# A change to a kernel

A Trainium2 kernel in Tile. Each change is traced through the code before it is run; then its result is given, and at the end why.

## The inputs

From the reference program:

~~~python
D_MODEL = 1024
BATCH = 1
SEQ = 512
DEPTH = 1
N_MEM = 256
RMS_EPS = 1e-6
GN_EPS = 1e-5
ATT_HEADS = 8
ATT_HEAD_DIM = 64
ATT_WIDTH = ATT_HEADS * ATT_HEAD_DIM
ROT_DIM = ATT_HEAD_DIM // 4
ROPE_THETA = 500000.0
DILATED_PATTERNS = ((128, 1), (512, 4), (2048, 16))
RET_HEADS = 4
RET_HEAD_DIM = 128
RET_WIDTH = RET_HEADS * RET_HEAD_DIM
RET_CHUNK = 128
RET_ROPE_THETA = 10000.0
MIX_WIDTH = ATT_WIDTH + RET_WIDTH
IN_PROJ_WIDTH = 3 * ATT_WIDTH + 4 * RET_WIDTH
XATT_HEADS = 4
XATT_HEAD_DIM = D_MODEL // XATT_HEADS
FFN_HIDDEN = -(-(8 * D_MODEL) // (3 * 256)) * 256
kernel_name = "hymba_dilated_retention_hybrid_layer"
_drawn_inputs = setup_inputs
def setup_inputs(seed: int = 0) -> dict:
    key = jax.random.key(seed)
    ks = jax.random.split(key, 20)
    def w(k, shape, fan_in):
        return jax.random.normal(k, shape, jnp.float32) * (fan_in ** -0.5)
    def gain(k, n):
        return 1.0 + 0.05 * jax.random.normal(k, (DEPTH, n), jnp.float32)
    return {
        "x": jax.random.normal(ks[0], (BATCH, SEQ, D_MODEL), jnp.float32),
        "mem": jax.random.normal(ks[1], (BATCH, N_MEM, D_MODEL), jnp.float32),
        "pre_mix_g": gain(ks[2], D_MODEL),
        "post_mix_g": gain(ks[3], D_MODEL),
        "w_in": w(ks[4], (DEPTH, D_MODEL, IN_PROJ_WIDTH), D_MODEL),
        "attn_gn_g": gain(ks[5], ATT_WIDTH),
        "ret_gn_g": gain(ks[6], RET_WIDTH),
        "w_out": w(ks[7], (DEPTH, MIX_WIDTH, D_MODEL), MIX_WIDTH),
        "pre_mem_g": gain(ks[8], D_MODEL),
        "post_mem_g": gain(ks[9], D_MODEL),
        "mem_norm_g": gain(ks[10], D_MODEL),
        "w_q_mem": w(ks[11], (DEPTH, D_MODEL, D_MODEL), D_MODEL),
        "w_kv_mem": w(ks[12], (DEPTH, D_MODEL, 2 * D_MODEL), D_MODEL),
        "w_o_mem": w(ks[13], (DEPTH, D_MODEL, D_MODEL), D_MODEL),
        "pre_ffn_g": gain(ks[14], D_MODEL),
        "post_ffn_g": gain(ks[15], D_MODEL),
        "w_gate_up": w(ks[16], (DEPTH, D_MODEL, 2 * FFN_HIDDEN), D_MODEL),
        "w_down": w(ks[17], (DEPTH, FFN_HIDDEN, D_MODEL), FFN_HIDDEN),
    }
def setup_inputs(seed=0):
    import zlib
    import numpy as np
    out = dict(_drawn_inputs(seed))
    spreads = {}
    factors = {'ret_gn_g': 2.731}
    for name, (base, spread) in spreads.items():
        noise = np.random.default_rng([zlib.crc32(name.encode()), seed]).standard_normal(out[name].shape)
        drawn = base * np.exp(spread * noise) if base else spread * noise
        out[name] = __import__('jax').numpy.asarray(drawn.astype(out[name].dtype))
    for name, factor in factors.items():
        out[name] = (out[name] * factor).astype(out[name].dtype)
    return out
~~~

## The kernel

This version passes the check below.

~~~python
import math
from contextlib import ExitStack
import numpy as np
import concourse.bass as bass
import concourse.tile as tile
from concourse import mybir
from concourse.masks import make_identity
from concourse._compat import with_exitstack
F32 = mybir.dt.float32
F32R = mybir.dt.float32r
BF16 = mybir.dt.bfloat16
I32 = mybir.dt.int32
AF = mybir.ActivationFunctionType
ALU = mybir.AluOpType
AX = mybir.AxisListType
P = 128
D = 1024
S = 512
NM = 256
KT = D // P
TB = S // P
AH, AD = 8, 64
RH, RD = 4, 128
ROT = 16
XH, XD = 4, 256
FF = 2816
FT = FF // P
EPS = 1e-6
GN_EPS = 1e-5
PATTERNS = ((128, 1), (512, 4), (2048, 16))
NEG = -1.0e30
@with_exitstack
def hybrid_layer(ctx, tc, t, out):
    nc = tc.nc
    cp = ctx.enter_context(tc.tile_pool(name="cp", bufs=1))
    up = ctx.enter_context(tc.tile_pool(name="up", bufs=21))
    rawp = ctx.enter_context(tc.tile_pool(name="rawp", bufs=2))
    wk = ctx.enter_context(tc.tile_pool(name="wk", bufs=4))
    sm = ctx.enter_context(tc.tile_pool(name="sm", bufs=4))
    psp = ctx.enter_context(tc.tile_pool(name="psp", bufs=8, space=bass.MemoryType.PSUM))
    cnt = [0]
    def uname(p):
        cnt[0] += 1
        return f"{p}{cnt[0]}"
    def bank(name):
        return psp.tile([P, 512], F32, tag="ps", name=uname(name))
    def unit(name, dt=F32):
        return up.tile([P, 2048], dt, tag="u", name=uname(name))
    def pair(name):
        return unit(name + "h", F32R), unit(name + "l", F32R)
    def work(name):
        return wk.tile([P, 512], F32, tag="w2k", name=uname(name))
    def row(name):
        return wk.tile([P, D], F32, tag="w4k", name=uname(name), bufs=2)
    def junk():
        return wk.tile([P, D], BF16, tag="junk", name=uname("junk"), bufs=1)
    def small(shape, name):
        big = math.prod(shape[1:]) > 8
        return sm.tile(shape, F32, tag="big" if big else "tiny", name=uname(name), bufs=2 if big else 32)
    def cut(pr, *idx):
        return pr[0][idx], pr[1][idx]
    def part(pr, c0, n):
        return pr[0][:, c0:c0 + n], pr[1][:, c0:c0 + n]
    def mm3(o, sta, mov, start, stop):
        (sh, sl), (mh, ml) = sta, mov
        nc.tensor.matmul(o, lhsT=sh, rhs=mh, start=start, stop=False)
        nc.tensor.matmul(o, lhsT=sh, rhs=ml, start=False, stop=False)
        nc.tensor.matmul(o, lhsT=sl, rhs=mh, start=False, stop=stop)
    def split(src, hi, lo, scale=None):
        if scale is None:
            nc.scalar.copy(hi, src)
            nc.vector.tensor_sub(lo, src, hi.bitcast(F32))
        else:
            nc.scalar.mul(hi, src, scale)
            nc.vector.scalar_tensor_tensor(lo, src, scale, hi.bitcast(F32), op0=ALU.mult, op1=ALU.subtract)
    chunks = [(name, i) for name, idx in (
        ("w_in", range(14)), ("w_kv", range(8)), ("w_out", (2, 3, 0, 1)), ("w_q", range(4)), ("w_o", range(4)),
        ("w_gu", range(FT)), ("w_dn", range(FT // 2))) for i in idx]
    loaded = {}
    def load(pieces=1, swap=False):
        key = chunks.pop(0)
        src = t[key[0]][key[1]]
        raw = rawp.tile([P, 2048], F32, tag="raw", name=uname("raw"))
        w = pair("w")
        n = 2048 // pieces
        for i in range(pieces):
            c = slice(i * n, (i + 1) * n)
            nc.sync.dma_start(raw[:, c], src[:, c])
        n = 2048 // max(2, pieces)
        for i in range(max(2, pieces)):
            c = slice(i * n, (i + 1) * n)
            if swap and i == 0:
                nc.vector.tensor_copy(w[0][:, c], raw[:, c])
                nc.vector.tensor_sub(w[1][:, c], raw[:, c], w[0][:, c].bitcast(F32))
            else:
                split(raw[:, c], w[0][:, c], w[1][:, c])
        loaded[key] = w
    def take(name, i, ahead=2):
        while (name, i) not in loaded:
            load()
        while chunks and len(loaded) - 1 < ahead:
            load()
        return loaded.pop((name, i))
    def ahead(name, i):
        while (name, i) in chunks:
            load()
    def rsqrt(v, n, name, e=None):
        e = e or nc.vector
        y = small([P, n], name + "y")
        w = small([P, n], name + "w")
        if n == 1:
            nv = small([P, 1], name + "n")
            e.tensor_scalar(y.bitcast(I32), v.bitcast(I32), -0.5, 1597463007.0, op0=ALU.mult, op1=ALU.add)
            e.tensor_scalar_mul(nv, v, -0.5)
            for _ in range(3):
                e.tensor_scalar(w, y, y, nv, op0=ALU.mult, op1=ALU.mult)
                e.tensor_scalar(y, w, 1.5, y, op0=ALU.add, op1=ALU.mult)
            return y
        nc.vector.tensor_scalar(y.bitcast(I32), v.bitcast(I32), -0.5, 1597463007.0, op0=ALU.mult, op1=ALU.add)
        for _ in range(3):
            nc.vector.tensor_mul(w, y, y)
            nc.vector.scalar_tensor_tensor(w, w, -0.5, v, op0=ALU.mult, op1=ALU.mult)
            nc.vector.scalar_tensor_tensor(y, w, 1.5, y, op0=ALU.add, op1=ALU.mult)
        return y
    def row_rstd(rows, n, width, name, eps=EPS, e=None):
        ss = small([P, n], name + "s")
        for i, r in enumerate(rows):
            nc.scalar.activation(junk()[:, :width], r, AF.Square, accum_out=ss[:, i:i + 1])
        v = small([P, n], name + "v")
        (e or nc.vector).tensor_scalar(v, ss, 1.0 / width, eps, op0=ALU.mult, op1=ALU.add)
        return rsqrt(v, n, name, e)
    def load_rows(name):
        x = [unit("x") for _ in range(2)]
        for i in range(2):
            nc.sync.dma_start(x[i].rearrange("p (b d) -> p b d", b=2),
                              t["x"][i * 256:(i + 1) * 256, :].rearrange("(b p) d -> p b d", p=P))
        return [x[b // 2][:, (b % 2) * D:(b % 2 + 1) * D] for b in range(TB)]
    def load_gain(name):
        g = wk.tile([P, D], F32, tag="g", name=uname("g"), bufs=2)
        src = t[name]
        nc.sync.dma_start(g, bass.AP(tensor=src.tensor, offset=src.offset, ap=[[0, P], [1, D]]))
        return g
    def bcast_row(col, n, dst):
        ps = bank("bc")
        for b in range(n):
            dg = wk.tile([P, P], F32, tag="diag", name=uname("diag"), bufs=1)
            nc.vector.tensor_scalar_mul(dg, ident, col[:, b:b + 1])
            nc.tensor.matmul(ps[:, b * P:(b + 1) * P], lhsT=ones, rhs=dg, start=True, stop=True)
        nc.vector.tensor_copy(dst, ps[:, :n * P])
    gT = cp.tile([P, 3, KT], F32, name="gT")
    nc.scalar.dma_start(gT, t["gT"])
    hT = [pair("hT") for _ in range(2)]
    def hx(k, c0, n):
        return part(hT[k // 4], (k % 4) * S + c0, n)
    def load_xT(k, between=None):
        raw = work("xraw")
        nc.sync.dma_start(raw, t["xT"][:, k, :])
        if between:
            between()
        split(raw, *hx(k, 0, S), gT[:, 0, k:k + 1])
    ident = cp.tile([P, P], F32, name="ident")
    ones = cp.tile([P, P], F32, name="ones")
    nc.gpsimd.memset(ones, 1.0)
    make_identity(nc, ident)
    nc.scalar.mul(junk()[:, :1], ones[:, :1], ones[:, :1])
    load_xT(0, lambda: load(4, True))
    load_xT(1)
    load_xT(2)
    load_xT(3)
    load(2)
    for k in range(4, KT):
        load_xT(k)
    load()
    x = load_rows("x")
    load()
    w_rqk = [take("w_in", i, 0) for i in range(4)]
    rope = unit("rope").rearrange("p (c s) -> p c s", c=4)
    nc.sync.dma_start(rope, t["rope"])
    warm = bank("warm")
    for _ in range(10):
        nc.tensor.matmul(warm[:, :P], lhsT=ones, rhs=ones, start=True, stop=True)
    rqT, rkT = unit("rqT"), unit("rkT")
    pss = [bank("rqk") for _ in range(8)]
    def rqk(f, k):
        w = w_rqk[k // 2]
        mm3(pss[f], part(w, (k % 2) * D + f * P, P), hx(k, 0, S), k == 0, k == KT - 1)
    for k in range(4):
        for f in range(8):
            rqk(f, k)
    ahead("w_in", 4)
    rstd0 = row_rstd(x, TB, D, "r0")
    rbc = None
    for f in range(8):
        for k in range(4, KT):
            rqk(f, k)
        ps = pss[f]
        if rbc is None:
            sc = work("sc")
            nc.scalar.copy(sc, ps)
            ps = sc
            pss[0] = None
            rbc = work("rbc")
            bcast_row(rstd0, TB, rbc)
            for i in range(4):
                nc.gpsimd.tensor_mul(rope[:, i, :], rope[:, i, :], rbc)
        dst = (rqT if f % 2 == 0 else rkT)[:, (f // 2) * S:(f // 2 + 1) * S]
        t1, t2 = work("t1"), work("t2")
        nc.vector.tensor_mul(t1, ps, rope[:, 0, :])
        nc.vector.tensor_mul(t2[0:64], ps[64:128], rope[64:128, 1, :])
        nc.vector.tensor_mul(t2[64:128], ps[0:64], rope[0:64, 1, :])
        nc.gpsimd.tensor_add(dst, t1, t2)
    w_rqk.clear()
    def tok_proj(c0, name, evict):
        ws = []
        def one(b):
            if b == 0:
                ws[:] = [take("w_in", c0, 1), take("w_in", c0 + 1, 2)]
            ps = bank(name)
            for k in range(KT):
                mm3(ps, hx(k, b * P, P), part(ws[k // 4], (k % 4) * 512, 512), k == 0, k == KT - 1)
            if b == TB - 1:
                ws.clear()
            evict(b, ps)
        return [lambda b=b: one(b) for b in range(TB)]
    rv, rg = unit("rv"), unit("rg")
    def evict_rv(b, ps):
        nc.scalar.mul(rv[:, b * 512:(b + 1) * 512], ps, rstd0[:, b:b + 1])
    def evict_rg(b, ps):
        nc.scalar.activation(rg[:, b * 512:(b + 1) * 512], ps, AF.Silu, scale=rstd0[:, b:b + 1])
    for f in tok_proj(4, "rv", evict_rv):
        f()
    rtab = unit("rtab")
    nc.sync.dma_start(rtab[:, :2 * 512], t["rtab"])
    decay, xi = (rtab[:, i * 512:(i + 1) * 512].rearrange("p (h s) -> p h s", h=RH) for i in range(2))
    zeta = cp.tile([P, RH], F32, name="zeta")
    nc.sync.dma_start(zeta, t["zeta"])
    lmask = cp.tile([P, S], F32, name="lmask")
    nc.sync.dma_start(lmask, t["lmask"])
    rgs = tok_proj(6, "rg", evict_rg)
    for f in rgs[:2]:
        f()
    yT = {}
    def yx(k, c0, n):
        return part(yT[k // 4], (k % 4) * S + c0, n)
    def y_transposed(src, k):
        if k // 4 not in yT:
            yT[k // 4] = pair("yT")
        ps = bank("yt")
        for b in range(TB):
            c = b * 512 + (k % 4) * P
            nc.tensor.transpose(ps[:, b * P:(b + 1) * P], src[:, c:c + P], ident)
        split(ps, *yx(k, 0, S), gT[:, 2, k:k + 1])
    off = [0, 512, 1024, 896]
    inn, key, state = {}, {}, {}
    def ret_inner(h):
        u = unit("ret")
        inn[h] = u
        ps, kt = bank("inn"), bank("kt")
        for c in range(TB):
            s0 = slice(h * S + c * P, h * S + (c + 1) * P)
            nc.tensor.matmul(ps[:, c * P:(c + 1) * P], lhsT=rkT[:, s0], rhs=rqT[:, s0], start=True, stop=True)
        for c in range(TB - 1):
            nc.tensor.transpose(kt[:, c * P:(c + 1) * P], rkT[:, h * S + c * P:h * S + (c + 1) * P], ident)
        nc.vector.tensor_mul(u[:, :512].rearrange("p (c s) -> p c s", c=TB), ps.rearrange("p (c s) -> p c s", c=TB),
                             decay[:, h, None, :].to_broadcast([P, TB, P]))
        nc.scalar.mul(u[:, 512:896], kt[:, :384], zeta[:, h:h + 1])
        nc.gpsimd.tensor_mul(u[:, 896:1280].rearrange("p (c s) -> p c s", c=TB - 1),
                             rqT[:, h * S + P:(h + 1) * S].rearrange("p (c s) -> p c s", c=TB - 1),
                             xi[:, h, None, :].to_broadcast([P, TB - 1, P]))
    def ret_state(h):
        u = inn[h]
        ps = bank("rs")
        for c in range(TB - 1):
            nc.tensor.matmul(ps[:, c * P:(c + 1) * P], lhsT=u[:, 512 + c * P:512 + (c + 1) * P],
                             rhs=rv[:, c * 512 + h * RD:c * 512 + (h + 1) * RD], start=True, stop=True)
        r = u[:, 1280:1664]
        nc.scalar.copy(r[:, :P], ps[:, :P])
        gamma = math.exp(P * math.log(1.0 - 2.0 ** (-5.0 - h)))
        for c in range(1, TB - 1):
            nc.vector.scalar_tensor_tensor(r[:, c * P:(c + 1) * P], r[:, (c - 1) * P:c * P], gamma,
                                           ps[:, c * P:(c + 1) * P], op0=ALU.mult, op1=ALU.add)
    def ret_outer(h):
        ro = bank("ro")
        u = inn.pop(h)
        st = small([P, TB, 6], "rst")
        mv = small([P, TB, 2], "rmv")
        for b in range(TB):
            o = ro[:, b * P:(b + 1) * P]
            nc.tensor.matmul(o, lhsT=u[:, b * P:(b + 1) * P], rhs=rv[:, b * 512 + h * RD:b * 512 + (h + 1) * RD],
                             start=True, stop=b == 0)
            if b:
                nc.tensor.matmul(o, lhsT=u[:, 896 + (b - 1) * P:896 + b * P], rhs=u[:, 1280 + (b - 1) * P:1280 + b * P],
                                 start=False, stop=True)
        for b in range(TB):
            nc.vector.bn_stats(st[:, b, :], ro[:, b * P:(b + 1) * P])
        for b in range(TB):
            nc.vector.bn_aggr(mv[:, b, :], st[:, b, :])
        v = small([P, TB], "rvv")
        nc.vector.tensor_scalar(v, mv[:, :, 1], GN_EPS, None, op0=ALU.add)
        rs = rsqrt(v, TB, "rr")
        z = work("rz")
        nb = small([P, TB], "rnb")
        nc.gpsimd.tensor_mul(nb, mv[:, :, 0], rs)
        nc.gpsimd.tensor_scalar_mul(nb, nb, -1.0)
        for b in range(TB):
            nc.scalar.activation(z[:, b * P:(b + 1) * P], ro[:, b * P:(b + 1) * P], AF.Identity,
                                 bias=nb[:, b:b + 1], scale=rs[:, b:b + 1])
        rgh = rg.rearrange("p (b h d) -> p b h d", b=TB, h=RH)[:, :, h, :]
        nc.gpsimd.tensor_mul(rgh, z.rearrange("p (b d) -> p b d", b=TB), rgh)
    def ret_out(h):
        y_transposed(rg, 4 + h)
    qk = [unit("qk", F32R) for _ in range(4)]
    kl = unit("kl", F32R)
    av = unit("av")
    ha, hb = slice(0, 64), slice(64, 128)
    def split_q(f, v):
        for i, (h, g) in enumerate(((ha, hb), (hb, ha))):
            o = qk[f][:, i * S:(i + 1) * S]
            nc.scalar.copy(o[h], v[h])
            nc.vector.tensor_sub(o[g], v[h], o[h].bitcast(F32))
    def split_k(f, v):
        for i, (h, g) in enumerate(((ha, hb), (hb, ha))):
            o = qk[f][:, (2 + i) * S:(3 + i) * S]
            nc.scalar.copy(o[h], v[h])
            nc.vector.tensor_sub(kl[h, f * S:(f + 1) * S], v[h], o[h].bitcast(F32))
            nc.scalar.copy(o[g], o[h].bitcast(F32))
    hr = ROT // 2
    swap = [*range(hr, ROT), *range(hr), *range(ROT, 32)]
    late = []
    def flush():
        while late:
            fn, f, v = late.pop()
            fn(f, v)
    def head_proj(c0, store, name):
        ws = {}
        def one(f):
            if f % 2 == 0:
                ws[0] = take("w_in", c0 + f // 2)
            w = ws[0]
            ps = bank(name)
            for k in range(KT):
                mm3(ps, part(w, k * 256 + (f % 2) * P, P), hx(k, 0, S), k == 0, k == KT - 1)
            t1, t2 = work("t1"), work("t2")
            nc.vector.tensor_mul(t1, ps, rope[:, 2, :])
            nc.vector.stream_shuffle(t2, ps, swap)
            e = nc.vector if f == 3 else nc.gpsimd
            e.tensor_mul(t2, t2, rope[:, 3, :])
            e.tensor_add(t1, t1, t2)
            flush()
            late.append((store, f, t1))
        return [lambda f=f: one(f) for f in range(4)]
    def evict_av(b, ps):
        nc.scalar.mul(av[:, b * 512:(b + 1) * 512], ps, rstd0[:, b:b + 1])
    scale = AD ** -0.5
    poff = [512 + 384, 1024, 512, 0]
    sbank = [(2, 0), (2, 256), (1, 0), (0, 0)]
    pts, pTs, oTb, lsum = {}, {}, {}, {}
    ya = unit("ya")
    def att_scores(h):
        pr, hh = h // 2, h % 2
        rows = slice(hh * 64, hh * 64 + 64)
        if hh == 0:
            lsum[pr] = small([P, TB, 2], "al")
        l = lsum[pr]
        pt = unit("p")
        mx = small([P, TB], "amx")
        nm = small([P, TB], "anm")
        bk = [bank("s") for _ in range(3)]
        for qb in (3, 2, 0, 1):
            n = (qb + 1) * P
            nn = max(n, 256)
            c = qk[pr][:, hh * S + qb * P:hh * S + (qb + 1) * P]
            ps = bk[sbank[qb][0]][:, sbank[qb][1]:sbank[qb][1] + nn]
            nc.tensor.matmul(ps, lhsT=c, rhs=qk[pr][:, (2 + hh) * S:(2 + hh) * S + nn], start=True, stop=False)
            nc.tensor.matmul(ps, lhsT=c[rows], rhs=kl[rows, pr * S:pr * S + nn], start=False, stop=True)
        for qb in (3, 2, 0, 1):
            n = (qb + 1) * P
            ps = bk[sbank[qb][0]][:, sbank[qb][1]:sbank[qb][1] + n]
            nc.vector.tensor_tensor_reduce(pt[:, poff[qb]:poff[qb] + n], ps, lmask[:, S - n:S], scale,
                                           -3.0e38, ALU.add, ALU.max, mx[:, qb:qb + 1])
        nc.vector.tensor_scalar_mul(nm, mx, -1.0)
        for qb in (3, 2, 0, 1):
            c = slice(poff[qb], poff[qb] + (qb + 1) * P)
            nc.scalar.activation(pt[:, c], pt[:, c], AF.Exp, bias=nm[:, qb:qb + 1], scale=1.0,
                                 accum_out=l[:, qb, hh:hh + 1])
        pts[h] = pt
    def att_transposes(h):
        pt = pts.pop(h)
        u = unit("pT")
        bk = [bank("ptr") for _ in range(3)]
        for kb in (0, 1, 3, 2):
            ps = bk[off[kb] // 512]
            for qb in range(kb, TB):
                o = off[kb] % 512 + (qb - kb) * P
                nc.tensor.transpose(ps[:, o:o + P], pt[:, poff[qb] + kb * P:poff[qb] + (kb + 1) * P], ident)
        nc.scalar.copy(u[:, 0:512], bk[0])
        nc.vector.tensor_copy(u[:, 512:1024], bk[1])
        nc.scalar.copy(u[:, 1024:1280], bk[2][:, :256])
        pTs[h] = u
    def att_values(h):
        pr, hh = h // 2, h % 2
        rows = slice(hh * 64, hh * 64 + 64)
        if hh == 0:
            oTb[pr] = bank("oT")
        u = pTs.pop(h)
        for kb in range(TB):
            nc.tensor.matmul(oTb[pr][rows, kb * P:S], lhsT=av[:, kb * 512 + h * AD:kb * 512 + (h + 1) * AD],
                             rhs=u[:, off[kb]:off[kb] + S - kb * P], start=kb == 0, stop=kb == TB - 1)
        if hh == 1:
            ot = work("ot")
            nc.scalar.copy(ot, oTb.pop(pr))
            oTb[pr] = ot
    def att_norm(pr):
        ot = oTb.pop(pr)
        l = lsum.pop(pr)
        ps = bank("otr")
        for b in range(TB):
            nc.tensor.transpose(ps[:, b * P:(b + 1) * P], ot[:, b * P:(b + 1) * P], ident)
        sq = work("sq")
        nc.scalar.activation(sq, ps, AF.Square)
        ss = small([P, TB, 2], "ass")
        nc.vector.tensor_reduce(ss, sq.rearrange("p (b h d) -> p b h d", b=TB, h=2), axis=AX.X, op=ALU.add)
        l2 = small([P, TB, 2], "al2")
        nc.vector.tensor_mul(l2, l, l)
        nc.vector.tensor_scalar_mul(l2, l2, EPS)
        v = small([P, TB * 2], "avv")
        nc.vector.scalar_tensor_tensor(v.rearrange("p (b h) -> p b h", b=TB), ss, 1.0 / AD, l2,
                                       op0=ALU.mult, op1=ALU.add)
        rs = rsqrt(v, TB * 2, "ar").rearrange("p (b h) -> p b h", b=TB)
        y = ya.rearrange("p (b q h d) -> p b q h d", b=TB, q=4, h=2)[:, :, pr]
        nc.vector.tensor_tensor(y,
                                ps.rearrange("p (b h d) -> p b h d", b=TB, h=2),
                                rs[:, :, :, None].to_broadcast([P, TB, 2, AD]), op=ALU.mult)
    def att_out(pr):
        y_transposed(ya, pr)
    mem = {}
    def mem_prepare():
        raw = rawp.tile([P, KT, NM], F32, tag="raw", name=uname("memTr"))
        nc.sync.dma_start(raw, t["memT"])
        m = pair("memT")
        for k in range(KT):
            split(raw[:, k, :], *part(m, k * NM, NM), gT[:, 1, k:k + 1])
        mem["T"] = m
        mem["k"], mem["v"] = pair("kT"), pair("vm")
    def mem_stats():
        mrow = rawp.tile([P, 2, D], F32, tag="raw", name=uname("mrow"))
        nc.sync.dma_start(mrow, t["mem"].rearrange("(b p) d -> p b d", p=P))
        mem["r"] = row_rstd([mrow[:, b, :] for b in range(2)], 2, D, "rm")
        mem["bc"] = cp.tile([P, NM], F32, name="mbc")
        bcast_row(mem["r"], 2, mem["bc"])
    def mem_keys(f):
        if f % 2 == 0:
            mem["w"] = take("w_kv", f // 2, 1)
        ps = bank("mk")
        for k in range(KT):
            mm3(ps[:, :NM], part(mem["w"], k * 256 + (f % 2) * P, P), part(mem["T"], k * NM, NM), k == 0, k == KT - 1)
        kf = work("kf")
        nc.vector.tensor_mul(kf[:, :NM], ps[:, :NM], mem["bc"])
        hi, lo = part(mem["k"], f * NM, NM)
        nc.scalar.copy(hi, kf[:, :NM])
        nc.gpsimd.tensor_sub(lo, kf[:, :NM], hi.bitcast(F32))
    def mem_values(c, b):
        if b == 0:
            mem["w"] = [take("w_kv", 4 + 2 * c + i, i) for i in range(2)]
        ps = bank("mv")
        for k in range(KT):
            mm3(ps, part(mem["T"], k * NM + b * P, P), part(mem["w"][k // 4], (k % 4) * 512, 512), k == 0, k == KT - 1)
        vf = work("vf")
        nc.scalar.mul(vf, ps, mem["r"][:, b:b + 1])
        hi, lo = part(mem["v"], b * D + c * 512, 512)
        nc.scalar.copy(hi, vf)
        nc.gpsimd.tensor_sub(lo, vf, hi.bitcast(F32))
    aq = head_proj(8, split_q, "aq")
    ak = head_proj(10, split_k, "ak")
    ret_inner(0)
    rgs[2]()
    ret_inner(1)
    ret_state(0)
    rgs[3]()
    mem_stats()
    rest = aq + ak
    for step in ((ret_outer, 0), None, (ret_state, 1), (ret_inner, 2), None, (ret_outer, 1), (ret_state, 2), None,
                 (ret_inner, 3), (ret_outer, 2), None, (ret_state, 3), None, (ret_outer, 3)):
        if step:
            step[0](step[1])
        else:
            rest.pop(0)()
    avs = tok_proj(12, "av", evict_av)
    for f in rest:
        f()
    avs[0]()
    flush()
    avs[1]()
    att_scores(0)
    avs[2]()
    att_scores(1)
    avs[3]()
    mem_prepare()
    fill = [lambda f=f: mem_keys(f) for f in range(8)] + [lambda c=c, b=b: mem_values(c, b) for c in range(2) for b in range(2)]
    def filler(n=1):
        for _ in range(n):
            if fill:
                fill.pop(0)()
    for i in range(AH):
        if i != 1:
            att_transposes(i)
        if i:
            filler()
        if i % 2 == 0 and i >= 2:
            att_norm(i // 2 - 1)
        if i + 2 < AH:
            att_scores(i + 2)
        if i == 0:
            att_transposes(1)
        if i % 3 == 2:
            filler()
        att_values(i)
    x = load_rows("x")
    g1 = load_gain("post_mix_g")
    ret_out(0)
    att_norm(3)
    ret_out(1)
    filler()
    ret_out(2)
    ret_out(3)
    for p in range(3):
        att_out(p)
    ahead("w_out", 2)
    filler(9)
    att_out(3)
    w_out = {c: take("w_out", c, 0) for c in (2, 3, 0, 1)}
    def residual(pss, b, g, e=None, cuts=((0, 512), (512, 512))):
        e = e or nc.vector
        ss = small([P, len(cuts)], "ps")
        z = row("z")
        v = small([P, 1], "pv")
        for i, (c0, n) in enumerate(cuts):
            c = slice(c0, c0 + n)
            ps = pss[c0 // 512][:, c0 % 512:c0 % 512 + n]
            nc.scalar.activation(junk()[:, :n], ps, AF.Square, accum_out=ss[:, i:i + 1])
            e.tensor_scalar(v, ss[:, i:i + 1], 1.0 / D, v if i else EPS, op0=ALU.mult, op1=ALU.add)
            nc.vector.tensor_mul(z[:, c], ps, g[:, c])
        rs = rsqrt(v, 1, "pr", e)
        for c0, n in cuts:
            c = slice(c0, c0 + n)
            nc.vector.scalar_tensor_tensor(x[b][:, c], z[:, c], rs, x[b][:, c], op0=ALU.mult, op1=ALU.add)
    def normed(b, g, e=None):
        rs = row_rstd([x[b]], 1, D, "nr", e=e)
        h = row("h")
        nc.vector.scalar_tensor_tensor(h, x[b], rs, g, op0=ALU.mult, op1=ALU.mult)
        return h
    def transposed(src, dst, nt, c0):
        for half in range(2):
            ps = bank("tp")
            for j in range(4):
                k = half * 4 + j
                nc.tensor.transpose(ps[:, j * P:(j + 1) * P], src[:, k * P:(k + 1) * P], ident)
            d = [a.rearrange("p (k s) -> p k s", s=nt)[:, half * 4:half * 4 + 4, c0:c0 + P] for a in dst(half)]
            split(ps.rearrange("p (k s) -> p k s", k=4), *d)
    order = (4, 5, 6, 7, 0, 1, 2, 3)
    def out_proj(bs, lhs, ws, ks, name, outer, mid=None):
        pss = {b: [bank(name) for _ in range(2)] for b in bs}
        def one(b, n, i):
            k = ks[i]
            mm3(pss[b][n], lhs(k, b), part(ws[k // 2], (k % 2) * D + n * 512, 512), i == 0, i == KT - 1)
        for c in range(outer):
            for b in bs:
                for n in range(2):
                    for i in (2 * c, 2 * c + 1):
                        one(b, n, i)
        for b in bs:
            for n in range(2):
                if mid and (b, n) == (bs[-1], 1 if len(bs) == 1 else 0):
                    mid()
                for i in range(2 * outer, KT):
                    one(b, n, i)
        return pss
    def y_lhs(k, b):
        return yx(k, b * P, P)
    g2 = load_gain("pre_mem_g")
    HT = 2
    h2 = {}
    def mix_half(hf, mid=None):
        bs = (2 * hf, 2 * hf + 1)
        pss = out_proj(bs, y_lhs, w_out, order, "o1", 2, mid)
        hs = []
        for b in bs:
            e = nc.gpsimd if b == 3 else nc.vector
            residual(pss[b], b, g1, e)
            hs.append(normed(b, g2, e))
        return hs
    def to_half(hs, hf, store):
        p = pair("hh")
        for i, h in enumerate(hs):
            transposed(h, lambda half: p, 256, i * P)
        store[hf] = p
    hs0 = mix_half(0)
    hs1 = mix_half(1, lambda: to_half(hs0, 0, h2))
    w_out.clear()
    wq = [take("w_q", c, 0) for c in range(4)]
    qT, pT, oT = {}, {}, {}
    def query(hf, f):
        if f == 0:
            qT[hf] = pair("qT")
        ps = bank("q")
        for k in range(KT):
            mm3(ps[:, :256], part(wq[f // 2], k * 256 + (f % 2) * P, P), part(h2[hf], k * 256, 256), k == 0, k == KT - 1)
        split(ps[:, :256], *part(qT[hf], f * 256, 256))
    xs = XD ** -0.5
    pms = {}
    def x_scores(b):
        hf, c0 = b // 2, (b % 2) * P
        pm = row("pm")
        l = small([P, XH], "xl")
        mx = small([P, XH], "xm")
        nm = small([P, XH], "xn")
        rl = small([P, XH], "xr")
        kT = mem["k"]
        for hp in range(2):
            ps = bank("xs")
            for h in (2 * hp, 2 * hp + 1):
                for d in range(2):
                    f = 2 * h + d
                    mm3(ps[:, (h % 2) * NM:(h % 2 + 1) * NM], part(qT[hf], f * 256 + c0, P), part(kT, f * NM, NM),
                        d == 0, d == 1)
            c = slice(2 * hp, 2 * hp + 2)
            nc.vector.tensor_reduce(mx[:, c], ps.rearrange("p (h m) -> p h m", h=2), axis=AX.X, op=ALU.max)
            nc.vector.tensor_scalar_mul(nm[:, c], mx[:, c], -xs)
            for h in (2 * hp, 2 * hp + 1):
                nc.scalar.activation(pm[:, h * NM:(h + 1) * NM], ps[:, (h % 2) * NM:(h % 2 + 1) * NM], AF.Exp,
                                     bias=nm[:, h:h + 1], scale=xs, accum_out=l[:, h:h + 1])
            nc.vector.reciprocal(rl[:, c], l[:, c])
            for h in (2 * hp, 2 * hp + 1):
                m = slice(h * NM, (h + 1) * NM)
                nc.vector.tensor_scalar_mul(pm[:, m], pm[:, m], rl[:, h:h + 1])
        pms[b] = pm
    def x_transposes(b):
        hf = b // 2
        if b % 2 == 0:
            pT[hf] = pair("xpT")
        transposed(pms.pop(b), lambda half: pT[hf], 256, (b % 2) * P)
    def x_values(hf):
        oT[hf] = pair("oTx")
        v = mem["v"]
        for f in range(8):
            h = f // 2
            ps = bank("xo")
            for m in range(2):
                mm3(ps[:, :256], part(v, m * D + f * P, P), part(pT[hf], (2 * h + m) * 256, 256), m == 0, m == 1)
            split(ps[:, :256], *part(oT[hf], f * 256, 256))
        del pT[hf]
    def o_lhs(k, b):
        return part(oT[b // 2], k * 256 + (b % 2) * P, P)
    for f in range(8):
        query(0, f)
    to_half(hs1, 1, h2)
    for f in range(4):
        query(1, f)
    x_scores(0)
    query(1, 4)
    query(1, 5)
    x_scores(1)
    query(1, 6)
    query(1, 7)
    h2.clear()
    wo = [take("w_o", c, 0) for c in range(4)]
    g3 = load_gain("post_mem_g")
    x_transposes(0)
    x_scores(2)
    x_transposes(1)
    x_scores(3)
    x_values(0)
    x_transposes(2)
    nat = tuple(range(KT))
    g4 = load_gain("pre_ffn_g")
    h3 = [pair("h3") for _ in range(2)]
    def mem_block(b, mid=None):
        residual(out_proj((b,), o_lhs, wo, nat, "o2", 0, mid)[b], b, g3, nc.gpsimd)
        return normed(b, g4, nc.gpsimd)
    def h3_block(h, b):
        transposed(h, lambda half: [a.rearrange("p (k s) -> p k s", k=4) for a in h3[half]], S, b * P)
    def to_h3(h, b):
        for half in range(2):
            ps = bank("tp")
            for j in range(4):
                k = half * 4 + j
                nc.tensor.transpose(ps[:, j * P:(j + 1) * P], h[:, k * P:(k + 1) * P], ident)
            d = [a.rearrange("p (k s) -> p k s", k=4)[:, :, b * P:(b + 1) * P] for a in h3[half]]
            split(ps.rearrange("p (k s) -> p k s", k=4), *d)
    h = mem_block(0, lambda: x_transposes(3))
    x_values(1)
    ha = mem_block(1)
    to_h3(h, 0)
    hb = mem_block(2)
    to_h3(ha, 1)
    hc = mem_block(3)
    af = []
    def gx(k, c0, n):
        return part(h3[k // 4], (k % 4) * S + c0, n)
    def gate_up(w, pg, pu, c0, n):
        for j, ps in enumerate((pg, pu)):
            for k in range(KT):
                mm3(ps[:, c0:c0 + n], part(w, k * 256 + j * P, P), gx(k, c0, n), k == 0, k == KT - 1)
    def swish(f, pg, pu):
        sg = work("sg")
        nc.scalar.activation(sg, pg, AF.Silu)
        if f % 4 == 0:
            af.append(unit("af"))
        nc.vector.tensor_mul(af[-1][:, (f % 4) * S:(f % 4 + 1) * S], sg, pu)
    first = []
    for f in range(2):
        w, pg, pu = take("w_gu", f), bank("g"), bank("u")
        gate_up(w, pg, pu, 0, 256)
        if f == 0:
            to_h3(hb, 2)
        first.append((w, pg, pu))
    to_h3(hc, 3)
    for f, (w, pg, pu) in enumerate(first):
        gate_up(w, pg, pu, 256, 256)
        swish(f, pg, pu)
    first.clear()
    for f in range(2, FT):
        w, pg, pu = take("w_gu", f), bank("g"), bank("u")
        gate_up(w, pg, pu, 0, S)
        swish(f, pg, pu)
    g5 = load_gain("post_ffn_g")
    aT = {}
    def split_a(i):
        hi, lo = pair("a")
        for j in range(min(4, FT - 4 * i)):
            c = slice(j * S, (j + 1) * S)
            nc.scalar.copy(hi[:, c], af[i][:, c])
            nc.gpsimd.tensor_sub(lo[:, c], af[i][:, c], hi[:, c].bitcast(F32))
        aT[i] = hi, lo
    pss = [[bank("dn") for _ in range(2)] for _ in range(TB)]
    NL = 4
    halves = ((0, 512), (512, 512))
    cuts = [halves] * TB
    def down(b, c0, n, k, w):
        mm3(pss[b][c0 // 512][:, c0 % 512:c0 % 512 + n], part(aT[k // 4], (k % 4) * S + b * P, P),
            part(w, (k % 2) * D + c0, n), k == 0, k == FT - 1)
    for c in range(FT // 2 - NL):
        if c % 2 == 0:
            split_a(c // 2)
        w = take("w_dn", c)
        for b in range(TB):
            for c0, n in cuts[b]:
                for k in (2 * c, 2 * c + 1):
                    down(b, c0, n, k, w)
    for i in range(len(af)):
        if i not in aT:
            split_a(i)
    ws = [take("w_dn", c, 0) for c in range(FT // 2 - NL, FT // 2)]
    for b in range(TB):
        for c0, n in cuts[b]:
            for k in range(FT - 2 * NL, FT):
                down(b, c0, n, k, ws[k // 2 - (FT // 2 - NL)])
        residual(pss[b], b, g5, cuts=cuts[b])
        for i, (c0, n) in enumerate(cuts[b]):
            (nc.sync, nc.scalar)[i % 2].dma_start(out[b * P:(b + 1) * P, c0:c0 + n], x[b][:, c0:c0 + n])
def _constants():
    f = np.float32
    pos = np.arange(S).astype(f)
    def table(dim, theta):
        inv = (f(theta) ** (-(np.arange(0, dim, 2).astype(f) / f(dim)))).astype(f)
        ang = pos[:, None] * inv[None, :]
        return np.cos(ang).astype(f), np.sin(ang).astype(f)
    rope = np.zeros((P, 4, S), f)
    cos, sin = table(RD, 10000.0)
    rope[:64, 0], rope[64:, 0] = cos.T, cos.T
    rope[:64, 1], rope[64:, 1] = sin.T, -sin.T
    cos, sin = table(ROT, 500000.0)
    rope[:, 2] = 1.0
    for r in (0, 64):
        rope[r:r + 8, 2], rope[r + 8:r + 16, 2] = cos.T, cos.T
        rope[r:r + 8, 3], rope[r + 8:r + 16, 3] = -sin.T, sin.T
    log_g = np.log(f(1.0) - f(2.0) ** (f(-5.0) - np.arange(RH, dtype=f))).astype(f)
    n = np.arange(P, dtype=f)
    rel = n[None, None, :] - n[:, None, None]
    decay = np.where(rel >= 0, np.exp(log_g[None, :, None] * np.maximum(rel, 0)), 0) * RD ** -0.5
    xi = np.broadcast_to(np.exp(log_g[:, None] * (n + 1)), (P, RH, P))
    rtab = np.concatenate([decay.reshape(P, -1), xi.reshape(P, -1)], axis=1)
    zeta = np.exp(log_g[None, :] * (P - 1 - n[:, None])) * RD ** -0.5
    d = np.arange(P)[:, None] + (S - P) - np.arange(S)[None, :]
    cnt = sum(((d >= 0) & (d <= w) & (d % r == 0)).astype(np.int64) for w, r in PATTERNS)
    lmask = np.where(cnt > 0, np.log(np.maximum(cnt, 1)) / AD ** -0.5, NEG)
    return {"rope": rope, "rtab": np.ascontiguousarray(rtab, f), "zeta": np.ascontiguousarray(zeta, f), "lmask": np.ascontiguousarray(lmask, f)}
def _layout(inp):
    a = {k: np.asarray(v) for k, v in inp.items()}
    def cols(w, c0):
        return w[:, c0:c0 + 256].reshape(KT, P, 256).transpose(1, 0, 2).reshape(P, 2048)
    def tiles(w, ca, cb):
        return np.concatenate([w[:, ca:ca + P].reshape(KT, P, P), w[:, cb:cb + P].reshape(KT, P, P)], axis=2) \
            .transpose(1, 0, 2).reshape(P, 2048)
    def wide(w, c0, half):
        return w[half * 512:(half + 1) * 512, c0:c0 + 512].reshape(4, P, 512).transpose(1, 0, 2).reshape(P, 2048)
    def rows(w):
        n = w.shape[0] // 256
        return w.reshape(n, 2, P, w.shape[1]).transpose(0, 2, 1, 3).reshape(n, P, 2048)
    wi = a["w_in"][0]
    rqk = np.concatenate([wi[:, c0 + h * P:c0 + (h + 1) * P] for h in range(RH) for c0 in (1536, 2048)], axis=1)
    w_in = list(rows(rqk))
    for c0 in (2560, 3072):
        w_in += [wide(wi, c0, 0), wide(wi, c0, 1)]
    for c0 in (0, 512):
        w_in += [cols(wi, c0), cols(wi, c0 + 256)]
    w_in += [wide(wi, 1024, 0), wide(wi, 1024, 1)]
    kv = a["w_kv_mem"][0]
    w_kv = [cols(kv, 256 * c) for c in range(4)]
    for c0 in (1024, 1536):
        w_kv += [wide(kv, c0, 0), wide(kv, c0, 1)]
    gu = a["w_gate_up"][0]
    w_gu = [tiles(gu, f * P, FF + f * P) for f in range(FT)]
    x = a["x"][0]
    mem = a["mem"][0]
    gT = np.stack([a["pre_mix_g"][0], a["mem_norm_g"][0],
                   np.concatenate([a["attn_gn_g"][0], a["ret_gn_g"][0]])])
    return {
        "x": x, "xT": x.T.reshape(KT, P, S).transpose(1, 0, 2),
        "mem": mem, "memT": mem.T.reshape(KT, P, NM).transpose(1, 0, 2),
        "gT": gT.reshape(3, KT, P).transpose(2, 0, 1),
        "w_in": np.stack(w_in), "w_kv": np.stack(w_kv), "w_out": rows(a["w_out"][0]),
        "w_q": np.stack([cols(a["w_q_mem"][0], 256 * c) for c in range(4)]), "w_o": rows(a["w_o_mem"][0]),
        "w_gu": np.stack(w_gu), "w_dn": rows(a["w_down"][0]),
        "post_mix_g": a["post_mix_g"], "pre_mem_g": a["pre_mem_g"], "post_mem_g": a["post_mem_g"],
        "pre_ffn_g": a["pre_ffn_g"], "post_ffn_g": a["post_ffn_g"],
    }
def kernel(**inputs):
    import concourse.bacc as _bacc
    import concourse.tile as _tile
    from concourse.bass_utils import run_bass_kernel_spmd as _run
    nc = _bacc.Bacc("TRN2", target_bir_lowering=False, num_devices=1, dynamic_dma_scratch_size=1024)
    arrays, aps = {}, {}
    for name, v in {**_layout(inputs), **_constants()}.items():
        v = np.ascontiguousarray(v)
        arrays[f"in_{name}"] = v
        aps[name] = nc.dram_tensor(f"in_{name}", v.shape, mybir.dt.from_np(v.dtype), kind="ExternalInput").ap()
    out = nc.dram_tensor("out_0", (S, D), F32, kind="ExternalOutput").ap()
    with _tile.TileContext(nc) as tc:
        hybrid_layer(tc, aps, out)
    r = _run(nc, [arrays], core_ids=[0])
    return r.results[0]["out_0"].reshape(1, S, D)
~~~

## The check

Each version is built for the chip and then run in the instruction-level simulator with its race detector on. The run must end, and the outputs must be finite and agree with the reference within bounds. A version can fail by a data race, a semaphore race, a deadlock, NaN or inf, wrong values, a read of memory that it has not written, or a refusal by the build. The simulator fills memory that was never written with NaN and refuses most reads of bytes that still belong to an earlier tile. Tile gives a tile its slot at its first write; tiles of one tag take their slots in the order in which the code first writes them, while other ready work may be reordered; a deadlock over slots is found when the kernel is built.

## Change 1, to the kernel above

~~~diff
--- before.py
+++ after.py
@@ -33,7 +33,7 @@
 def hybrid_layer(ctx, tc, t, out):
     nc = tc.nc
     cp = ctx.enter_context(tc.tile_pool(name="cp", bufs=1))
-    up = ctx.enter_context(tc.tile_pool(name="up", bufs=21))
+    up = ctx.enter_context(tc.tile_pool(name="up", bufs=22))
     rawp = ctx.enter_context(tc.tile_pool(name="rawp", bufs=2))
     wk = ctx.enter_context(tc.tile_pool(name="wk", bufs=4))
     sm = ctx.enter_context(tc.tile_pool(name="sm", bufs=4))
@@ -77,9 +77,30 @@
         ("w_in", range(14)), ("w_kv", range(8)), ("w_out", (2, 3, 0, 1)), ("w_q", range(4)), ("w_o", range(4)),
         ("w_gu", range(FT)), ("w_dn", range(FT // 2))) for i in idx]
     loaded = {}
+    def load_blocks(src):
+        raw = rawp.tile([P, 2048], F32, tag="raw", name=uname("raw"))
+        nc.sync.dma_start(raw, src)
+        a11, a12, a22, a21 = (raw[:, i * 512:(i + 1) * 512] for i in range(4))
+        wa, wb = pair("wa"), pair("wb")
+        sa, sb = row("sa"), row("sb")
+        s1, s2, s3, s4 = sa[:, :512], sa[:, 512:], sb[:, :512], sb[:, 512:]
+        nc.vector.tensor_add(s1, a21, a22)
+        split(raw[:, :1024], *part(wa, 0, 1024))
+        nc.gpsimd.tensor_sub(s2, s1, a11)
+        split(a22, *part(wa, 1024, 512))
+        nc.gpsimd.tensor_sub(s3, a11, a21)
+        split(s1, *part(wa, 1536, 512))
+        nc.gpsimd.tensor_sub(s4, a12, s2)
+        split(s2, *part(wb, 0, 512))
+        split(s3, *part(wb, 512, 512))
+        split(s4, *part(wb, 1024, 512))
+        return wa, wb
     def load(pieces=1, swap=False):
         key = chunks.pop(0)
         src = t[key[0]][key[1]]
+        if key[0] == "w_gu":
+            loaded[key] = load_blocks(src)
+            return
         raw = rawp.tile([P, 2048], F32, tag="raw", name=uname("raw"))
         w = pair("w")
         n = 2048 // pieces
@@ -136,7 +157,7 @@
                               t["x"][i * 256:(i + 1) * 256, :].rearrange("(b p) d -> p b d", p=P))
         return [x[b // 2][:, (b % 2) * D:(b % 2 + 1) * D] for b in range(TB)]
     def load_gain(name):
-        g = wk.tile([P, D], F32, tag="g", name=uname("g"), bufs=2)
+        g = unit("g")[:, :D]
         src = t[name]
         nc.sync.dma_start(g, bass.AP(tensor=src.tensor, offset=src.offset, ap=[[0, P], [1, D]]))
         return g
@@ -673,56 +694,102 @@
     x_transposes(2)
     nat = tuple(range(KT))
     g4 = load_gain("pre_ffn_g")
-    h3 = [pair("h3") for _ in range(2)]
+    bx, braw = {}, unit("braw").rearrange("p (i k s) -> p i k s", i=2, k=4)
+    def bview(name, c0):
+        if name not in bx:
+            bx[name] = unit("b" + name, F32R)
+        v = bx[name].rearrange("p (i k s) -> p i k s", i=2, k=4)
+        return v[:, 0, :, c0:c0 + P], v[:, 1, :, c0:c0 + P]
     def mem_block(b, mid=None):
-        residual(out_proj((b,), o_lhs, wo, nat, "o2", 0, mid)[b], b, g3, nc.gpsimd)
-        return normed(b, g4, nc.gpsimd)
-    def h3_block(h, b):
-        transposed(h, lambda half: [a.rearrange("p (k s) -> p k s", k=4) for a in h3[half]], S, b * P)
-    def to_h3(h, b):
+        e = nc.vector if b == TB - 1 else nc.gpsimd
+        residual(out_proj((b,), o_lhs, wo, nat, "o2", 0, mid)[b], b, g3, e)
+        return normed(b, g4, e)
+    def to_b(h, b):
+        c0 = (b % 2) * P
+        pv = []
         for half in range(2):
             ps = bank("tp")
             for j in range(4):
                 k = half * 4 + j
                 nc.tensor.transpose(ps[:, j * P:(j + 1) * P], h[:, k * P:(k + 1) * P], ident)
-            d = [a.rearrange("p (k s) -> p k s", k=4)[:, :, b * P:(b + 1) * P] for a in h3[half]]
-            split(ps.rearrange("p (k s) -> p k s", k=4), *d)
+            pv.append(ps.rearrange("p (k s) -> p k s", k=4))
+            if b < 2:
+                split(pv[half], *bview(("B11", "B21")[half], c0))
+                nc.scalar.copy(braw[:, half, :, c0:c0 + P], pv[half])
+        if b < 2:
+            return
+        t1, t2, t3, t4, b12 = (work(n).rearrange("p (k s) -> p k s", k=4) for n in ("t1", "t2", "t3", "t4", "b12"))
+        nc.vector.tensor_sub(t1, pv[0], braw[:, 0, :, c0:c0 + P])
+        nc.scalar.copy(b12, pv[0])
+        split(t1, *bview("T1", c0))
+        nc.vector.tensor_sub(t2, pv[1], t1)
+        nc.gpsimd.tensor_sub(t4, braw[:, 1, :, c0:c0 + P], t2)
+        split(t2, *bview("T2", c0))
+        nc.vector.tensor_sub(t3, pv[1], b12)
+        split(pv[1], *bview("B22", c0))
+        split(t3, *bview("T3", c0))
+        split(t4, *bview("T4", c0))
     h = mem_block(0, lambda: x_transposes(3))
     x_values(1)
     ha = mem_block(1)
-    to_h3(h, 0)
+    to_b(h, 0)
     hb = mem_block(2)
-    to_h3(ha, 1)
+    to_b(ha, 1)
     hc = mem_block(3)
     af = []
-    def gx(k, c0, n):
-        return part(h3[k // 4], (k % 4) * S + c0, n)
-    def gate_up(w, pg, pu, c0, n):
-        for j, ps in enumerate((pg, pu)):
-            for k in range(KT):
-                mm3(ps[:, c0:c0 + n], part(w, k * 256 + j * P, P), gx(k, c0, n), k == 0, k == KT - 1)
-    def swish(f, pg, pu):
-        sg = work("sg")
-        nc.scalar.activation(sg, pg, AF.Silu)
+    prods = {1: (0, 0, "B11"), 2: (0, 512, "B21"), 4: (0, 1024, "T4"), 5: (0, 1536, "T1"),
+             6: (1, 0, "T2"), 7: (1, 512, "T3"), 3: (1, 1024, "B22")}
+    H = S // 2
+    def product(i, w, ps, start=True):
+        u, c0, name = prods[i]
+        for k in range(4):
+            x_ = bx[name][:, k * H:(k + 1) * H], bx[name][:, 1024 + k * H:1024 + (k + 1) * H]
+            mm3(ps, part(w[u], c0 + k * P, P), x_, start and k == 0, k == 3)
+    ffn = {}
+    def ffn_first(f):
+        w, p, q = take("w_gu", f), bank("p"), bank("q2")
+        product(1, w, p[:, :H])
+        s1, c = work("s1"), work("c")
+        nc.scalar.copy(s1[:, :H], p[:, :H])
+        ffn[f] = w, p, q, s1, c
+    def ffn_second(f):
+        w, p, q, s1, c = ffn[f]
+        product(2, w, q[:, :H])
+        nc.vector.tensor_add(c[:, :H], s1[:, :H], q[:, :H])
+    def ffn_mid(f):
+        w, p, q, s1, c = ffn[f]
+        product(5, w, q[:, H:])
+        product(6, w, p[:, :H], False)
+        nc.scalar.copy(s1[:, H:], p[:, :H])
+        product(4, w, q[:, :H])
+        nc.vector.tensor_add(c[:, H:], s1[:, H:], q[:, H:])
+    def ffn_last(f):
+        w, p, q, s1, c = ffn.pop(f)
+        product(7, w, p[:, :H], False)
+        nc.scalar.copy(s1[:, :H], p[:, :H])
+        product(3, w, p[:, H:])
+        u = work("u")
+        nc.vector.tensor_add(u.rearrange("p (i s) -> p i s", i=2), q.rearrange("p (i s) -> p i s", i=2),
+                             s1[:, None, :H].to_broadcast([P, 2, H]))
+        nc.vector.tensor_add(c[:, H:], c[:, H:], p[:, H:])
+        nc.scalar.activation(c, c, AF.Silu)
         if f % 4 == 0:
             af.append(unit("af"))
-        nc.vector.tensor_mul(af[-1][:, (f % 4) * S:(f % 4 + 1) * S], sg, pu)
-    first = []
-    for f in range(2):
-        w, pg, pu = take("w_gu", f), bank("g"), bank("u")
-        gate_up(w, pg, pu, 0, 256)
-        if f == 0:
-            to_h3(hb, 2)
-        first.append((w, pg, pu))
-    to_h3(hc, 3)
-    for f, (w, pg, pu) in enumerate(first):
-        gate_up(w, pg, pu, 256, 256)
-        swish(f, pg, pu)
-    first.clear()
-    for f in range(2, FT):
-        w, pg, pu = take("w_gu", f), bank("g"), bank("u")
-        gate_up(w, pg, pu, 0, S)
-        swish(f, pg, pu)
+        nc.vector.tensor_mul(af[-1][:, (f % 4) * S:(f % 4 + 1) * S], c, u)
+    ffn_first(0)
+    ffn_second(0)
+    to_b(hb, 2)
+    ffn_first(1)
+    ffn_second(1)
+    to_b(hc, 3)
+    for f in range(FT):
+        if f > 1:
+            ffn_second(f)
+        ffn_mid(f)
+        if 1 < f + 1 < FT and f + 1 not in ffn:
+            ffn_first(f + 1)
+        ffn_last(f)
+    bx.clear()
     g5 = load_gain("post_ffn_g")
     aT = {}
     def split_a(i):
@@ -789,9 +856,9 @@
     a = {k: np.asarray(v) for k, v in inp.items()}
     def cols(w, c0):
         return w[:, c0:c0 + 256].reshape(KT, P, 256).transpose(1, 0, 2).reshape(P, 2048)
-    def tiles(w, ca, cb):
-        return np.concatenate([w[:, ca:ca + P].reshape(KT, P, P), w[:, cb:cb + P].reshape(KT, P, P)], axis=2) \
-            .transpose(1, 0, 2).reshape(P, 2048)
+    def blocks(w, ca, cb):
+        g, u = w[:, ca:ca + P].reshape(2, 4, P, P), w[:, cb:cb + P].reshape(2, 4, P, P)
+        return np.stack([g[0], g[1], u[1], u[0]]).reshape(16, P, P).transpose(1, 0, 2).reshape(P, 2048)
     def wide(w, c0, half):
         return w[half * 512:(half + 1) * 512, c0:c0 + 512].reshape(4, P, 512).transpose(1, 0, 2).reshape(P, 2048)
     def rows(w):
@@ -810,7 +877,7 @@
     for c0 in (1024, 1536):
         w_kv += [wide(kv, c0, 0), wide(kv, c0, 1)]
     gu = a["w_gate_up"][0]
-    w_gu = [tiles(gu, f * P, FF + f * P) for f in range(FT)]
+    w_gu = [blocks(gu, f * P, FF + f * P) for f in range(FT)]
     x = a["x"][0]
     mem = a["mem"][0]
     gT = np.stack([a["pre_mix_g"][0], a["mem_norm_g"][0],
~~~

### Trace

1. The hunks, in order.
 - `up` goes from 21 to 22 slots of [P, 2048] F32.
 - `load_blocks` is new. It uses one `raw`, two pairs (four `u` slots) and two `row` tiles (tag `w4k`, bufs=2). `load` routes `w_gu` to it.
 - `load_gain` moves from tag `g` (bufs=2) to a `u` slot.
 - `h3` becomes `bx` (seven F32R units) plus `braw`. `to_h3` becomes `to_b`, with up to five `work` tiles per call.
 - `gate_up`/`swish` become `product` and `ffn_first/second/mid/last`. These use banks `p` and `q2` and `work` tiles `s1`, `c`, `u`.
 - `mem_block` picks the engine by `b`; `tiles` becomes `blocks` on the host.

2. Space. `up` grows by 2048 × 4 = 8192 bytes per partition. Tag `g` had 2 × 1024 × 4 = 8192 bytes and is gone. The net change is zero, so the SBUF total does not move.

3. Is the algebra right? `np.stack([g[0], g[1], u[1], u[0]])` gives a11, a12, a22, a21, matching the unpacking in `load_blocks`. There s1 = a21+a22, s2 = s1−a11, s3 = a11−a21, s4 = a12−s2. In `to_b`, t1 = B12−B11, t2 = B22−t1, t3 = B22−B12, t4 = B21−t2. `prods` pairs a11·B11, a12·B21, a22·T4, s1·T1, s2·T2, s3·T3, s4·B22. The gate halves are P1+P2 and P1+P6+P5+P3. The up halves are P1+P6+P7+P4 and P1+P6+P7+P5. With t4 carrying the opposite sign to the usual T2−B21, P4 is rightly added. The values are correct on paper.

4. PSUM written-bits. `product(1)` starts `p[:, :H]`, and `product(6, ..., False)` and `product(7, ..., False)` add to it. The Trainium skill's PSUM page says a first matmul clears bits over its whole 2 KiB bank. Does another start fall in `p` between them? P2, P5 and P4 go to `q`; P3 starts `p[:, H:]` only after P7. In `q`, the start of P5 clears P2's bits but not its data, and P4's start then overwrites P2 after `tensor_add(c[:, :H], s1[:, :H], q[:, :H])` has read it. P4's start leaves P5's data intact. That closes it.

5. Engine legality. The GpSimd subtractions in `load_blocks` take raw and row tiles, and `t4` takes `braw` and `t2`; all are SBUF. `tensor_sub(t1, pv[0], braw...)`, `t2`, `t3` and the final `u` add each have at most one PSUM input. `split(pv[half], ...)` also has one. These operands are legal.

6. `work` slots. The allocator is `wk.tile([P, 512], F32, tag="w2k", ...)` with no `bufs`, in `tile_pool(name="wk", bufs=4)`. Neither line is changed by the diff, so the tag has four slots. Who holds them around the first `to_b(hb, 2)`?
 - `ffn_first(0)`: `nc.scalar.copy(s1[:, :H], p[:, :H])` first-writes s1_0, slot 1.
 - `ffn_second(0)`: `nc.vector.tensor_add(c[:, :H], ...)` first-writes c_0, slot 2.
 - s1_0 is written again by `nc.scalar.copy(s1[:, H:], ...)` in `ffn_mid(0)` and used in `ffn_last(0)`. c_0 is last read by the multiply into `af`. Both stay allocated until `ffn_last(0)`.

7. `to_b(hb, 2)` by hand. The first writes in code order are t1, b12, t2, t4, t3.
 - t1 takes slot 3 and b12 takes slot 4.
 - t2 is first written by `nc.vector.tensor_sub(t2, pv[1], t1)`. It needs a slot, so one of s1_0, c_0, t1, b12 must be released.
 - t1 cannot go: that very instruction reads it.
 - b12 cannot go: `nc.vector.tensor_sub(t3, pv[1], b12)` reads it, and t3's first write comes after t2's in the tag's order.
 - s1_0 and c_0 cannot go before `ffn_last(0)`.

8. Could reordering free s1_0 and c_0? `ffn_last(0)` runs `product(7, ...)` on `bx["T3"]` and `product(3, ...)` on `bx["B22"]`, and `ffn_mid(0)` runs on T1, T2, T4. T2 is filled by `split(t2, *bview("T2", c0))`, so it needs t2. Thus t2 waits for a slot, the slot waits for `ffn_last(0)`, and that waits for t2. No order of ready instructions breaks this cycle.

9. Would an earlier release of older `work` tiles add a fifth slot? No: four slots were counted with every older holder already gone. A second count agrees. Before `to_b(hc, 3)`, `ffn_first(1)` and `ffn_second(1)` claim s1_1 and c_1, so s1_0, c_0, s1_1, c_1 fill all four slots, and even t1 of `to_b(hc, 3)` has none. Those four wait in turn on T tiles whose second halves come from that call.

10. `w4k`, two slots. `take("w_gu", 0)` has `ahead=2`, so it loads chunks 0, 1 and 2, each wanting `sa` and `sb`, while hb and hc hold both rows. hb needs only its transposes to be released, and those need banks and not rows, so this place alone is tight but not shown to be a cycle.

11. `u`, 22 slots. Three chunks take 12, `bx` 7, `braw` 1 and `x` 2, which is 22. The fourth chunk waits for chunk 0's four slots, freed once P3 of f=0 is done. The first `af` can follow when `braw` goes. Later `af` tiles squeeze the prefetch, since 2 + 7 + 12 + 2 = 23. That delays loads; a second cycle there is not established and would be the same class.

12. Weighing. The arithmetic, the PSUM bits and the operand placement hold. The `w2k` cycle of steps 6–8 is certain on every schedule, since it follows from four slots, the tag's code order of first writes and true data dependences, and it is found when the kernel is built, before any value could be compared. The forecast is a slot deadlock: s1_0, c_0, t1 and b12 hold the tag while t2 waits.

Verdict before the run: it deadlocks (chance of passing: 4 in 100).

### Result

The version deadlocked.

~~~text
DeadlockException: Deadlock detected!
Tile t2697_4288 (needed by I-4297, InstTensorTensor from kernel.py::725) is waiting for a slot of tag 'w2k' of pool 'wk' (bufs=4); all of that tag's slots are held by b12700_4291, c693_4262, s1692_4261, t1696_4287.
Tile q2734_4528 (needed by I-4574, InstMatmult from kernel.py::66) is waiting for a slot of tag 'ps' of pool 'psp' (bufs=8); all of that tag's slots are held by p690_4247, p713_4336, p733_4527, q2691_4248, q2714_4337, tp695_4282, tp717_4366, tp718_4371.
Tile raw738_4625 (needed by I-4626, InstDMACopy from kernel.py::82) is waiting for a slot of tag 'raw' of pool 'rawp' (bufs=2); all of that tag's slots are held by raw706_4312, raw726_4503.
Tile sa731_4509 (needed by I-4511, InstTensorTensor from kernel.py::87) is waiting for a slot of tag 'w4k' of pool 'wk' (bufs=2); all of that tag's slots are held by sa711_4318, sb712_4319.
If the tiles on a line above must be live at the same time, raise bufs= for their tag or give some of them another tag.
  line 906, in kernel: with _tile.TileContext(nc) as tc:
~~~

## Trying a fix

Steps 6 to 9 found this fault: t2697 needs a fifth `w2k` slot while s1692, c693, t1696 and b12700 hold all four, and s1715 and c716 would crowd the second call. The `ps`, `raw` and `w4k` lines are stalled followers. The repair must shorten lives within four slots.

~~~diff
--- before.py
+++ after.py
@@ -719,15 +719,14 @@
         if b < 2:
             return
-        t1, t2, t3, t4, b12 = (work(n).rearrange("p (k s) -> p k s", k=4) for n in ("t1", "t2", "t3", "t4", "b12"))
+        t1, t2, t3, t4 = (work(n).rearrange("p (k s) -> p k s", k=4) for n in ("t1", "t2", "t3", "t4"))
         nc.vector.tensor_sub(t1, pv[0], braw[:, 0, :, c0:c0 + P])
-        nc.scalar.copy(b12, pv[0])
         split(t1, *bview("T1", c0))
         nc.vector.tensor_sub(t2, pv[1], t1)
         nc.gpsimd.tensor_sub(t4, braw[:, 1, :, c0:c0 + P], t2)
         split(t2, *bview("T2", c0))
-        nc.vector.tensor_sub(t3, pv[1], b12)
+        split(t4, *bview("T4", c0))
+        nc.vector.tensor_sub(t3, t2, braw[:, 0, :, c0:c0 + P])
         split(pv[1], *bview("B22", c0))
         split(t3, *bview("T3", c0))
-        split(t4, *bview("T4", c0))
     h = mem_block(0, lambda: x_transposes(3))
     x_values(1)
@@ -751,10 +750,10 @@
         product(1, w, p[:, :H])
         s1, c = work("s1"), work("c")
-        nc.scalar.copy(s1[:, :H], p[:, :H])
+        nc.scalar.copy(c[:, :H], p[:, :H])
         ffn[f] = w, p, q, s1, c
     def ffn_second(f):
         w, p, q, s1, c = ffn[f]
         product(2, w, q[:, :H])
-        nc.vector.tensor_add(c[:, :H], s1[:, :H], q[:, :H])
+        nc.vector.tensor_add(c[:, :H], c[:, :H], q[:, :H])
     def ffn_mid(f):
         w, p, q, s1, c = ffn[f]
~~~

Only c_0 and c_1 now span the second `to_b`; t1 and t2 take the other two slots, t4 follows t1 and t3 follows t4. Later c, u, the next c and the next s1 make four. T3 = T2 − B11 is the same algebra with slightly different rounding, and no space is added. For `u`, an `af` may wait for the next block's weights, but that block's products need no new `u` slot. The remaining risk is a hidden fault behind the deadlock. Chance of passing: 86 in 100.

The patched version stopped with an error in the simulator.

~~~text
RuntimeError: I-4404: start=False matmul into p690_4247 outside an open accumulation group in that PSUM bank (none started, already stopped, or the data belongs to another group): missing start=True?
~~~

### A second try, on top of the first

The slot deadlock is gone; a fault that it hid now shows. Bank p690 is `p` of f=0. `product(1, ...)` opens its group at k == 0 and stops it at k == 3, and P1 is read. `ffn_mid` then calls `product(6, w, p[:, :H], False)`, so even its first matmul has start=False, into a group that has already stopped; I-4404 is likely that matmul. Step 4 followed the written bits but not this group rule. `product(7, ..., False)` in `ffn_last` repeats the slip. The repair must give each product its own group and carry the running sum elsewhere. P1 fits in the still empty `c[:, H:]`, and P1 + P6 in `s1[:, H:]`; vector adds replace the copies, without relying on a read inside an open group.

~~~diff
--- before.py
+++ after.py
@@ -740,9 +740,9 @@
              6: (1, 0, "T2"), 7: (1, 512, "T3"), 3: (1, 1024, "B22")}
     H = S // 2
-    def product(i, w, ps, start=True):
+    def product(i, w, ps):
         u, c0, name = prods[i]
         for k in range(4):
             x_ = bx[name][:, k * H:(k + 1) * H], bx[name][:, 1024 + k * H:1024 + (k + 1) * H]
-            mm3(ps, part(w[u], c0 + k * P, P), x_, start and k == 0, k == 3)
+            mm3(ps, part(w[u], c0 + k * P, P), x_, k == 0, k == 3)
     ffn = {}
     def ffn_first(f):
@@ -750,21 +750,21 @@
         product(1, w, p[:, :H])
         s1, c = work("s1"), work("c")
-        nc.scalar.copy(c[:, :H], p[:, :H])
+        nc.scalar.copy(c[:, H:], p[:, :H])
         ffn[f] = w, p, q, s1, c
     def ffn_second(f):
         w, p, q, s1, c = ffn[f]
         product(2, w, q[:, :H])
-        nc.vector.tensor_add(c[:, :H], c[:, :H], q[:, :H])
+        nc.vector.tensor_add(c[:, :H], c[:, H:], q[:, :H])
     def ffn_mid(f):
         w, p, q, s1, c = ffn[f]
         product(5, w, q[:, H:])
-        product(6, w, p[:, :H], False)
-        nc.scalar.copy(s1[:, H:], p[:, :H])
+        product(6, w, p[:, :H])
+        nc.vector.tensor_add(s1[:, H:], c[:, H:], p[:, :H])
         product(4, w, q[:, :H])
         nc.vector.tensor_add(c[:, H:], s1[:, H:], q[:, H:])
     def ffn_last(f):
         w, p, q, s1, c = ffn.pop(f)
-        product(7, w, p[:, :H], False)
-        nc.scalar.copy(s1[:, :H], p[:, :H])
+        product(7, w, p[:, :H])
+        nc.vector.tensor_add(s1[:, :H], s1[:, H:], p[:, :H])
         product(3, w, p[:, H:])
         u = work("u")
~~~

Every product now starts and stops its own group, and each add has one PSUM input. P1 stays in `c[:, H:]` until P6 is added; only then does that half receive P1 + P6 + P5. P7 then gives the shared sum in `s1[:, :H]`. First writes of c and s1 stay where they were, so the slot count holds, and no matmul is added. The order of float additions moves slightly; the remaining risk is a value bound or a fault further on. Chance of passing: 88 in 100.

The patched version passed the check.

The run confirms that the two patches together end the deadlock and the refused accumulation, and that the values stay within bounds; the patched version was not run on a chip. The patch removes the slot cycle and meets the simulator's group rule. It gives up accumulating P6 and P7 in PSUM, and in the second `to_b` t4 waits for t1 and t3 for t4. More `bufs` for `w2k` was another place, and the "must" of each try is stricter than what was shown; no hunk was tested alone.

## Why change 1 failed

The rule comes from the message, the printed pool and the check's account of slots: a slot returns only after the tile's last use, and first writes of one tag follow code order. In the earlier passing kernel `to_h3` took no work tile, and `swish` held only `sg`, so nothing was held across such a call.

The second rule comes from the simulator's message: for matmuls issued as in this kernel, it refuses a start=False matmul that falls outside an accumulation group still open in its bank. In the earlier kernel each group of `gate_up` ran from k == 0 to k == KT - 1 without a stop between. On the chip the Trainium skill's PSUM page gives the stop flag no observable effect, so this second refusal rests on the simulator's rule. By the written bits, the removed start=False matmuls would add to P1 there, so the second patch satisfies the check and removes no wrong sum on a chip.

On a chip. The build stops while the instructions are being ordered, so no program exists and nothing reaches a chip.

The trace in hindsight. Steps 6 to 8 decided it, and they hold.

Step 4 is false where it says "That closes it." It followed the written bits and left out the stop at the end of `product(1)`, after which the simulator refused a start=False matmul into that bank, by the code order the first of product 6. Step 12's line that the PSUM bits hold is true of the bits alone. The build stopped first, so the verdict was right all the same.

Step 9's second jam, at `to_b(hc, 3)`, is a sound count but was not reached, since the build stopped at the first. In the patched version c_0, c_1 and two t tiles fill the four slots there, and the passing run bears that out.

Step 10's doubt is settled: the `w4k` holders come from a later chunk, so the rows of hb and hc had been released and that place made no cycle of its own. Step 11's squeeze on `u` made no cycle in the patched version, which passed with 22 slots.

The deciding steps rested on printed lines.

To carry over. When a change keeps tiles of a shared tag live across a call that first-writes more tiles of that tag, count the held tiles plus those the call needs together against `bufs`, and check whether the held ones can be released only through that call's results. When a matmul adds to an earlier sum with start=False, check the stop flags of that sum's group as well as the written bits.
